# A change to a kernel

A Trainium2 kernel in raw Bass. Each change is traced through the code before it is run; then its result is given, and at the end why.

## The inputs

From the reference program:

~~~python
D_MODEL = 1024
BATCH = 1
SEQ = 512
DEPTH = 2
GRID_W = 64
CTX_LEN = 256
HEAD_DIM = 64
BRANCH_W = 256
N_BRANCH = 4
A_Q_HEADS = 4
A_KV_HEADS = 2
D_Q_HEADS = 4
D_KV_HEADS = 2
FNET_GROUPS = 4
SGU_GROUPS = 4
GROUP_W = 64
CHUNK = 128
Q_BLOCK = 128
WINDOW = 128
ROPE_BASE = 10000.0
EPS = 1e-6
KV_W = 128
IN_SIZES = (BRANCH_W, KV_W, KV_W, BRANCH_W,
            BRANCH_W, KV_W, KV_W, BRANCH_W,
            BRANCH_W, BRANCH_W,
            BRANCH_W, BRANCH_W, BRANCH_W)
IN_W = 9 * BRANCH_W + 4 * KV_W
CHUNK_2 = 64
ROPE_THETA = 10000.0
NORM_EPS = 1e-6
F32 = jnp.float32
SSM_HEAD_DIM = 64
SSM_HEADS = D_MODEL // SSM_HEAD_DIM
SSM_INNER = SSM_HEADS * SSM_HEAD_DIM
SSM_STATE = 128
SSM_GROUPS = 2
CONV_WIDTH = 4
SSM_CONV_CH = SSM_INNER + 2 * SSM_GROUPS * SSM_STATE
DIFF_HEAD_DIM = 64
DIFF_HEADS = D_MODEL // (2 * DIFF_HEAD_DIM)
DIFF_WIDTH = DIFF_HEADS * 2 * DIFF_HEAD_DIM
EVEN_SIZES = (SSM_INNER, SSM_CONV_CH, SSM_HEADS, DIFF_WIDTH, DIFF_WIDTH, DIFF_WIDTH)
def setup_inputs(seed=0):
    out = dict(first_inputs(seed))
    for name, value in second_inputs(seed + 1).items():
        if name != "x":
            out[name + "_2"] = value
    return out
def setup_inputs(seed=0):
    import zlib
    import numpy as np
    out = dict(_drawn_inputs(seed))
    spreads = {}
    factors = {'ctx': 3.239,
     'norm_w': 6.703,
     'qn_a': 8.0,
     'kn_a': 8.0,
     'qn_d': 8.0,
     'kn_d': 8.0,
     'sink_d': 8.0,
     'b_sp': 8.0,
     'b_merge': 8.0,
     'norm_mix_2': 20.873,
     'ev_conv_b_2': 58.688,
     'ev_d_skip_2': 200.0,
     'ev_gate_norm_2': 64.0,
     'ev_subln_2': 64.0,
     'od_lam_re_2': 64.0,
     'od_lam_im_2': 37.272,
     'od_log_step_2': 42.32,
     'od_b_re_2': 54.544,
     'od_b_im_2': 54.12,
     'od_c_re_2': 53.008,
     'od_c_im_2': 54.224,
     'od_d_skip_2': 64.0,
     'od_b_glu_2': 200.0,
     'od_q_norm_2': 200.0,
     'od_kv_norm_2': 200.0,
     'norm_ffn_2': 34.674,
     'norm_final_2': 186.497,
     'ev_lambdas_2': 3.704}
    for name, (base, spread) in spreads.items():
        noise = np.random.default_rng([zlib.crc32(name.encode()), seed]).standard_normal(out[name].shape)
        drawn = base * np.exp(spread * noise) if base else spread * noise
        out[name] = jnp.asarray(drawn.astype(out[name].dtype))
    for name, factor in factors.items():
        out[name] = (out[name] * factor).astype(out[name].dtype)
    return out
~~~

## The kernel

This version passes the check below. Parts that the changes do not touch are left out, as marked.

~~~python
import concourse.bass as bass
from concourse import mybir
from contextlib import ExitStack
import numpy as np
F32 = mybir.dt.float32
I32 = mybir.dt.int32
F32R = mybir.dt.float32r
ACT = mybir.ActivationFunctionType
ALU = mybir.AluOpType
AX = mybir.AxisListType
P = 128
D = 1024
KD = D // P
SEQ = 512
CTX = 256
TOK = SEQ + CTX
# ... lines 17 to 19 left out
PANEL = 256
EPS = 1e-6
NEG = -3.0e38
BANK = 512
ARENA = 53120
FFN = 2816
KF = FFN // P
HALVES = (12, 10)
SSM_HEADS = 16
NCH = SEQ // P
S5G = 32
S5J = 8
S5K = SEQ // S5J
# ... lines 33 to 42 left out
        self.at, self.n = {}, 0
# ... lines 44 to 54 left out
PACK2 = Pack([("ones", 128), ("ident", 128), ("norm_mix", 16), ("norm_ffn", 16), ("norm_final", 8),
# ... lines 56 to 61 left out
def win_jobs(l):
    tiles = TILES if l == 0 else XT_TILES
    jobs = []
    for panel, kind in enumerate(WIN_KINDS):
        if kind in ("q", "z", "u"):
            jobs += [(panel, kind, m, "dve" if kind == "q" else "act") for m in range(2)]
        elif kind == "kv":
            jobs += [(panel, "k", 0, "dve")]
            jobs += [(panel, "vt", t, "dve") for t in range(TILES)]
        else:
            jobs += [(panel, kind, t, "dve" if kind == "f" else "act") for t in range(tiles)]
    return jobs
# ... lines 74 to 80 stand in the diff
    jobs = win_jobs(0)
    p = jobs[n][0]
    odd = [j for j in range(1, len(jobs), 2) if jobs[j][0] == p]
# ... lines 84 to 99 left out
PANEL0, JOB0, DONE, SPLITS, IS_SPLIT = {}, {}, [], [], []
# ... lines 101 to 129 left out
def build(nc, xt, ctxt, cvec, pack1, pack_c, w_fnet, w_ada, w_in, w_br, w_merge, w_out,
          pos, pack2, s5_bc, ev_w_in, ev_w_out, od_w_in, w_glu, w_uq, w_ukv, od_w_out, ffn_gate, ffn_up, ffn_down, out):
    ctx = ExitStack()
    with ctx:
        def sem(name):
            return ctx.enter_context(nc.semaphore(name))
        psum = ctx.enter_context(nc.psum_tensor("psum", [P, 8 * BANK], F32))
# ... lines 137 to 150 left out
        def take(*shape, at=None):
            if at is None:
                at = where[0]
                where[0] += -(-int(np.prod(shape)) // 16) * 16
            return place(at, shape, F32)
        def parts(*shape, at):
            return [place(start, shape, F32R) for start in at]
        xT = take(KD, TOK)
# ... lines 159 to 197 left out
        ada_first = [take(KD, PANEL, at=h_at + n * 2048) for n in range(6)] + [take(KD, PANEL, at=gate_at + n * 2048) for n in range(2)]
        sq1, rs1, ts1 = take(2, TOK, at=mrg_at), take(TOK, at=mrg_at + 2 * TOK), take(2, TOK, at=mrg_at + 3 * TOK)
# ... lines 200 to 205 left out
        pk2_at = (ARENA - PACK2.n) // 16 * 16
        pk2 = take(PACK2.n, at=pk2_at)
        def c2(name, *shape):
            a, n = PACK2.at[name]
            ap = pk2[:, a:a + n]
            if len(shape) > 1:
                names = "abcd"[:len(shape)]
                ap = ap.rearrange(f"p ({' '.join(names)}) -> p {' '.join(names)}",
                                  **{x: s for x, s in zip(names[1:], shape[1:])})
            return ap
# ... lines 216 to 218 left out
        A = h_at + 2 * KD * SEQ
        S = A + 16384
        sq2, rs2, ts2 = take(2, SEQ, at=S), take(SEQ, at=S + 1024), take(2, SEQ, at=S + 1536)
# ... lines 222 to 247 left out
        hid_parts = parts(HALVES[0], SEQ, at=(A, A + HALVES[0] * SEQ))
# ... lines 249 to 251 left out
        cq = take(3, SEQ, at=A + 2048)
        ckv = take(2, SEQ, at=A + 3584)
        sbc = take(4, S5G, 16, at=A + 4608)
# ... lines 255 to 260 stand in the diff
        yg = take(4, SEQ, at=A + 15616)
        yc = take(4, SEQ, at=A + 17664)
        qm, km = take(MLAH, SEQ, at=A + 6656), take(MLAH, SEQ, at=A + 10752)
        Tm = take(S5J, S5G, 16, at=h_at)
        ublk = take(S5G, S5K, at=h_at + 4096)
# ... lines 266 to 269 left out
        ysb = take(S5J, S5G, 16, at=w_at)
        sq3, rs3 = take(2, SEQ, at=w_at), take(SEQ, at=w_at + 1024)
        pr_mla = (take(2, 2, SEQ, at=w_at), take(2, SEQ, at=w_at + 2048))
        powers = take(4, S5J, S5G, at=w_at + 4096)
        tw = take(2, S5G, 16, at=w_at + 5120)
        r8 = take(S5G, S5K, at=w_at + 4096)
        k7 = take(SEQ, at=w_at + 6144)
        kr, cosm, sinm = (take(SEQ, at=w_at + 6656 + n * SEQ) for n in range(3))
        assert max(A + 19712, S + 3072) <= pk2_at
        NORM_AT = {name: (sq1, rs1, ts1) if name in ("l0", "l1") else (sq3, rs3, None) if name in ("q", "kv") else (sq2, rs2, ts2)
                   for name, _ in NORMS}
        u_dram = nc.dram_tensor("u_steps", (SEQ, SEQ), F32, kind="Internal").ap()
        ident, ones = c1("ident"), c1("ones")
        ident2, ones2 = c2("ident"), c2("ones")
# ... lines 284 to 290 stand in the diff
        gemm_done = sem("gemm_done")
        done = {e: sem(f"stage_done_{e}") for e in ("pe", "act", "dve")}
        ada_loaded = [sem(f"ada_loaded{n}") for n in range(ADA_FIRST // 2)]
# ... lines 294 to 299 left out
        act_order, dve_order = sem("act_order"), sem("dve_order")
        silu_ready = sem("silu_ready")
# ... lines 302 to 341 left out
        sub_squared = sem("sub_squared")
        sub_summed = sem("sub_summed")
        sub_var = sem("sub_var")
# ... lines 345 to 351 stand in the diff
        wt_copied = sem("wt_copied")
        wt_turned = sem("wt_turned")
        u_loaded = sem("u_loaded")
# ... lines 355 to 379 left out
        sin_ready = sem("sin_ready")
        lam_dot = sem("lam_dot")
        angle_ready = sem("angle_ready")
        y_high = sem("y_high")
        sub_std = sem("sub_std")
# ... lines 385 to 395 stand in the diff
        maxed3 = sem("maxed3")
        pos_loaded = sem("pos_loaded")
        hid_ready = sem("hid_ready")
# ... lines 399 to 403 left out
        def stage_end(me, eng, count=[]):
            count.append(me)
            n = count.count(me)
            eng.drain().then_inc(done[me], 1)
# ... lines 408 to 428 left out
        def _(sp):
            sp.dma_start(sil, cvec).then_inc(c_loaded, 16)
            ada_q = [PANEL0[f"ada.{p}"] + j for p, n in enumerate(ADA_AFTER) for j in range(n)]
            def free(q):
                if q >= 2 and IS_SPLIT[q - 2]:
                    sp.wait_ge(panel_split, SPLITS[q - 2])
                elif q - 2 in ada_q:
                    sp.wait_ge(ada_weighed, ADA_BY_DVE + ada_q.index(q - 2) + 1)
                elif q >= 2:
                    sp.wait_ge(gemm_done, DONE[q - 2])
            def stream(stage, src, k, n, iters):
# ... lines 440 to 444 left out
                with sp.Fori(1, iters) as i:
                    for s in range(2):
                        if IS_SPLIT[q0]:
                            sp.wait_ge(panel_split, i * 2 + (SPLITS[q0 + s] - 2))
                        else:
                            sp.wait_ge(gemm_done, i * per + (DONE[q0 + s] - per))
# ... lines 451 to 457 left out
            sp.dma_start(xT[:, :, 0:SEQ], xt).then_inc(x_loaded, 16)
            sp.dma_start(xT[:, :, SEQ:TOK], ctxt).then_inc(x_loaded, 16)
            sp.dma_start(pk1, pack1).then_inc(pack_loaded, 16)
            ada_v = w_ada.rearrange("l (k p) n -> p l k n", p=P)
            for n in range(8):
                sp.dma_start(ada_first[n], ada_v[:, 0, :, n * PANEL:(n + 1) * PANEL]).then_inc(ada_loaded[n // 2], 16)
            sp.wait_ge(fnet_zeroed, 1)
            for l in range(DEPTH):
# ... lines 466 to 472 stand in the diff
                    q = PANEL0[f"win{l}.{p}"]
                    load_panel(q, slot_view(q % 2, KD, PANEL), win_v[:, :, p * PANEL:(p + 1) * PANEL])
                    if l == 0:
# ... lines 476 to 486 left out
                def merge_turn(i, first):
# ... lines 488 to 490 left out
                    for r in range(4):
                        if not first:
                            sp.wait_ge(gemm_done, i * 8 + (JOB0[f"merge{l}"] + 2 * r - 6))
# ... lines 494 to 553 left out
        def _(pe):
# ... lines 555 to 567 left out
            def product(dst, weights, moving, k_tiles=KD, start=True, stop=True, each=None):
                for k in range(k_tiles):
                    if each:
                        each(k)
                    mm(dst, weights(0, k), moving(0, k), start=start and k == 0, stop=False)
                    mm(dst, weights(0, k), moving(1, k), start=False, stop=False)
                    last = mm(dst, weights(1, k), moving(0, k), start=False, stop=stop and k == k_tiles - 1)
                return last
# ... lines 576 to 599 left out
            def win(l):
# ... lines 601 to 604 left out
                for n, (p, kind, m, _) in enumerate(jobs):
# ... lines 606 to 624 left out
                    last.then_inc(gemm_done, 1)
# ... lines 626 to 641 left out
            def attention(l):
                units = attention_units(l)
                base = UNITS0[l]
                def scores(u):
                    b, t, h = units[u]
                    first, n_x, _ = unit_keys(b, t)
                    if u >= 2:
                        pe.wait_ge(exped, base + u - 1)
# ... lines 650 to 656 left out
                def turn_output(g):
                    pe.wait_ge(o_scaled, base + 4 * g + 4)
# ... lines 659 to 662 left out
                def turn(u):
                    b, t, h = units[u]
                    pe.wait_ge(exped, base + u + 1)
                    if u >= 1:
                        pe.wait_ge(turned_copied, base + l + u)
                    if u >= 6 and u % 4 == 2:
                        turn_output((u - 6) // 4)
                    for j in range(len(unit_keys(b, t)[2])):
                        last = nc.tensor.transpose(psum[:, 4 * BANK + j * P:4 * BANK + (j + 1) * P],
                                                   prob[:, u % 2, j * P:(j + 1) * P], ident)
                    last.then_inc(turned, 1)
                def mix(u):
                    b, t, h = units[u]
                    blocks = unit_keys(b, t)[2]
                    pe.wait_ge(turned_copied, base + l + u + 1)
                    if u >= 2:
                        pe.wait_ge(o_scaled, base + u - 1)
# ... lines 680 to 684 left out
                for u in range(len(units) + 3):
                    if u < len(units):
                        scores(u)
                    if 0 <= u - 2 < len(units):
                        turn(u - 2)
                    if u >= 3:
                        mix(u - 3)
# ... lines 692 to 697 stand in the diff
                                  start=True, stop=True)
                last.then_inc(fnet_w, 1)
                pe.wait_ge(cs_loaded, 16 * (l + 1))
                for pr in range(2):
                    for c in range(2):
                        o = (2 * pr + c) * BANK
# ... lines 704 to 713 left out
                for pr in range(2):
                    pe.wait_ge(dft_copied, 2 * l + pr + 1)
# ... lines 716 to 732 left out
            def merge(l):
                q0 = PANEL0[f"merge{l}"]
                width = TOK if l == 0 else SEQ
                def turn(i, first):
                    for r in range(4):
                        w = split_ready(q0 + r, i=i * 4)
                        for m in range(2):
# ... lines 740 to 755 left out
                            last.then_inc(gemm_done, 1)
# ... lines 757 to 759 left out
            def wout(l):
                q0 = PANEL0[f"wout{l}"]
                def turn(i, first):
                    for s in range(2):
                        w = split_ready(q0 + s, i=i * 2)
                        for m in range(2):
                            n = 2 * s + m
                            if not first:
                                pe.wait_ge(wout_added, i * 4 + (8 * l + n - 3))
                            elif n == 0:
                                pe.wait_ge(mrg_split, KD * (l + 1))
                            o = n * 2 * BANK
                            weights = lambda part, k: w[part][:, k, m * P:(m + 1) * P]
                            last = product(psum[:, o:o + SEQ], weights, lambda part, k: mrg_parts[part][:, k, 0:SEQ])
                            if l == 0:
                                last = product(psum[:, o + SEQ:o + TOK], weights, lambda part, k: mrg_parts[part][:, k, SEQ:TOK])
                            last.then_inc(gemm_done, 1)
# ... lines 777 to 783 stand in the diff
                    pe.wait_ge(silu_ready, 1)
                    for n in range(ADA_FIRST // 2):
                        pe.wait_ge(ada_loaded[n], 32)
                        last = ada_job(2 * n, ada_first[2 * n])
# ... lines 788 to 812 left out
            def split_job(bank, w, m, src, k_tiles=KD, start=True, stop=True, each=None):
                return product(psum[:, bank * BANK:(bank + 1) * BANK], lambda part, k: w[part][:, k, m:m + P],
                               lambda part, k: src[part][:, k, :], k_tiles, start, stop, each)
            h_of = lambda k: hT[:, k, 0:SEQ]
            def ev_zx():
                q0 = PANEL0["ev_zx"]
                for n in range(20):
# ... lines 820 to 826 left out
                    split_job(n % 6, w, (n % 2) * P, h2_parts, each=norm_tile(2) if n == 0 else None).then_inc(gemm_done, 1)
# ... lines 828 to 886 left out
            def ev_qkv():
# ... lines 888 to 894 left out
                for n in range(16):
# ... lines 896 to 899 left out
                    split_job(n % 4, w, (n % 2) * P, h2_parts).then_inc(gemm_done, 1)
# ... lines 901 to 904 left out
                for n in range(16):
# ... lines 906 to 914 left out
                    last.then_inc(gemm_done, 1)
            def diff_attention():
# ... lines 917 to 927 left out
                def turn(u):
                    h, i = units[u]
                    pe.wait_ge(p2_weighted, u + 1)
                    if u >= 2:
                        pe.wait_ge(p2T_ready, u - 1)
                    for j in range(i + 1):
                        o = (4 + u % 2) * BANK + j * P
                        last = nc.tensor.transpose(psum[:, o:o + P], pr_diff[0][:, u % 2, 0, j * P:(j + 1) * P], ident2)
                    last.then_inc(turned2, 1)
# ... lines 937 to 952 left out
            def ev_out():
# ... lines 954 to 958 left out
                for s in range(2):
                    for i in range(4):
                        w = split_ready(q0 + 4 * s + i)
                        for m in range(2):
# ... lines 963 to 966 left out
                            split_job(2 * i + m, w, m * P, (y_parts, od_parts)[s], start=s == 0, stop=s == 1).then_inc(gemm_done, 1)
            def ffn_up_(n, h):
                q0 = PANEL0[f"up{n}{h}"]
                base = KF * n + h * HALVES[0]
                def turn(i, first):
                    for s in range(2):
                        w = split_ready(q0 + s, i=i * 2)
                        for m in range(2):
                            if not first:
                                pe.wait_ge((gate_silu, hid_raw)[s], i * 2 + (base + m - 1))
                            fresh = norm_tile(3 + n) if first and h == 0 and s == 0 and m == 0 else None
                            split_job(2 * s + m, w, m * P, h2_parts, each=fresh).then_inc(gemm_done, 1)
                turn(0, True)
                with pe.Fori(1, HALVES[h] // 2) as i:
# ... lines 981 to 996 stand in the diff
                    if n % 2 == 0:
                        cols_n = PANEL if n < 8 else 160
                        w = slot_view(ready(q0 + n // 2), KD, cols_n)
                    if n >= 8:
                        pe.wait_ge(od_ready, n - 7)
                    if n < 9:
                        feature_job(n % 8, w, (n % 2) * P, h_of).then_inc(gemm_done, 1)
                    else:
                        for k in range(KD):
                            last = mm(psum[64:96, BANK:2 * BANK], w[:, k, P:P + 32], hT[:, k, 0:SEQ], start=k == 0, stop=k == KD - 1)
                        last.then_inc(gemm_done, 1)
                pe.wait_ge(od_ready, 10)
                mm(psum[64:96, 2 * BANK:3 * BANK], c2("swap_mla")[64:96, 64:96], kr[64:96, :], start=True, stop=True).then_inc(kr_swapped, 1)
            def s5_weights():
# ... lines 1011 to 1020 left out
            def s5_states():
# ... lines 1022 to 1027 left out
                for turn in range(2):
                    pe.wait_ge(s5_rot_ready, turn + 1)
# ... lines 1030 to 1033 left out
            def s5_outputs():
# ... lines 1035 to 1050 left out
            def od_low():
# ... lines 1052 to 1058 left out
                for h in range(MLAH):
# ... lines 1060 to 1063 left out
                    feature_job(h % 4, w, (h % 4) * 96, lambda k: cq[:, k, :], 96, 3).then_inc(gemm_done, 1)
# ... lines 1065 to 1068 left out
                for n in range(12):
# ... lines 1070 to 1074 left out
                    if n < 8:
                        feature_job(b, w, n * P, lambda k: ckv[:, k, :], 64, 2).then_inc(gemm_done, 1)
# ... lines 1077 to 1082 left out
            def mla():
# ... lines 1084 to 1091 left out
                def turn(u):
                    h, i = units[u]
                    pe.wait_ge(p3_weighted, u + 1)
                    if u >= 2:
                        pe.wait_ge(p3T_ready, u - 1)
                    for j in range(i + 1):
                        o = (4 + u % 2) * BANK + j * P
                        last = nc.tensor.transpose(psum[:, o:o + P], pr_mla[0][:, u % 2, 0, j * P:(j + 1) * P], ident2)
                    last.then_inc(turned3, 1)
# ... lines 1101 to 1120 left out
            def od_out_():
                q0 = PANEL0["od_out"]
                def turn(i, first):
                    for s in range(2):
                        w = slot_view(turn_ready(q0 + s, i), KD, PANEL)
                        for m in range(2):
                            n = 2 * s + m
                            if not first:
                                pe.wait_ge(odout_added, i * 4 + (n - 3))
                            feature_job(n, w, m * P, lambda k: yc[:, k, :] if k < 4 else yd[:, k - 4, :]).then_inc(gemm_done, 1)
# ... lines 1131 to 1143 left out
        def _(act):
# ... lines 1145 to 1149 left out
            def norm(name, src, width):
                b, k_tiles = NORM0[name], dict(NORMS)[name]
                sq, rs, _ = NORM_AT[name]
# ... lines 1153 to 1199 left out
            def attention(l):
                units = attention_units(l)
                base = UNITS0[l]
# ... lines 1203 to 1244 left out
            def merge(l):
                width = TOK if l == 0 else SEQ
                bm = c1("b_merge", DEPTH, 4, KD)
                def turn(i, first):
                    for r in range(4):
                        for m in range(2):
                            n = 2 * r + m
                            act.wait_ge(gemm_done, i * 8 + (JOB0[f"merge{l}"] + n + 1))
                            if n >= 2 or not first:
                                act.wait_ge(merge_used, i * 8 + (32 * l + n - 1))
                            o = m * 4 * BANK
                            f(gs[:, m, 0:width], psum[:, o:o + width], ACT.Sigmoid,
                              bias=bm[:, l, r, bass.ds(i * 2 + m, 1)]).then_inc(gate_sig, 1)
# ... lines 1258 to 1298 left out
            def ssd_heads():
# ... lines 1300 to 1306 left out
                def decays(h):
# ... lines 1308 to 1310 left out
                    for c in range(NCH):
                        last = f(em[:, h % 2, c * P:(c + 1) * P], tm[:, h % 2, c * P:(c + 1) * P], ACT.Exp,
                                 bias=nacsT[:, c * 16 + h:c * 16 + h + 1])
# ... lines 1314 to 1319 left out
            def sin_cos(sin, cos):
                order(f(cos, ang, ACT.Abs))
                f(sin, ang, ACT.Sin)
                f(cos, cos, ACT.Sin, scale=-1.0, bias=c2("half_pi")).then_inc(sin_ready, 1)
            def ev_qkv():
                act.wait_ge(lam_dot, 1)
                order(f(lamw[:, 2:4], lamw[:, 0:2], ACT.Exp))
                act.wait_ge(angle_ready, 1)
                sin_cos(sind, cosd)
                for n in range(16):
                    act.wait_ge(gemm_done, JOB0["ev_qk"] + n + 1)
# ... lines 1331 to 1333 left out
                for n in range(16):
                    act.wait_ge(gemm_done, JOB0["ev_v"] + n + 1)
                    t, p = n % 4, n // 4
                    f(vd[:, t, p * PANEL:(p + 1) * PANEL], psum[:, t * BANK:t * BANK + PANEL], ACT.Copy).then_inc(v_ready, 1)
            def soft2(streams, scale, scored_max, turned_s, mixed_s, p_sem, pT_sem):
# ... lines 1339 to 1366 left out
            def subln():
                r = vd.rearrange("p c n -> p (c n)")
                for h in range(9):
                    if h < 8:
                        if h >= 2:
                            act.wait_ge(sub_summed, h - 1)
                        f(sq2[:, h % 2, 0:SEQ], qk2[:, h, :], ACT.Square).then_inc(sub_squared, 1)
# ... lines 1374 to 1379 left out
            def ffn_up_(n, h):
                base = KF * n + h * HALVES[0]
                def turn(i, first):
                    for m in range(2):
                        act.wait_ge(gemm_done, i * 4 + (JOB0[f"up{n}{h}"] + m + 1))
                        if not first:
                            act.wait_ge(hid_raw, i * 2 + (base + m - 1))
                        f(sg[:, m, :], psum[:, m * BANK:(m + 1) * BANK], ACT.Silu).then_inc(gate_silu, 1)
                    for m in range(2):
                        act.wait_ge(hid_raw, i * 2 + (base + m + 1))
                        f(hid_parts[0][:, bass.ds(i * 2 + m, 1), :].rearrange("p o n -> p (o n)"), th[:, m, :], ACT.Copy).then_inc(hid_high, 1)
# ... lines 1391 to 1396 stand in the diff
                    act.wait_ge(normed_ready, KD * i + k + 1)
                    f(h2_parts[0][:, k, :], ts2[:, k % 2, :], ACT.Copy).then_inc(h_high, 1)
# ... lines 1399 to 1412 stand in the diff
                    if n < 4:
                        f(uT[:, n, :].rearrange("p (j k) -> p j k", j=S5J), src.rearrange("p (k j) -> p j k", j=S5J), ACT.Copy).then_inc(od_ready, 1)
                    elif n < 7:
# ... lines 1416 to 1420 left out
            def s5_weights():
# ... lines 1422 to 1425 left out
            def s5_states():
# ... lines 1427 to 1430 left out
            def s5_outputs():
# ... lines 1432 to 1438 left out
            def od_low():
                for h in range(MLAH):
                    act.wait_ge(gemm_done, JOB0["od_low"] + h + 1)
                    f(qm[0:96, h, :], psum[0:96, (h % 4) * BANK:(h % 4 + 1) * BANK], ACT.Copy).then_inc(qm_raw, 1)
                for n in range(12):
                    act.wait_ge(gemm_done, JOB0["od_low"] + 8 + n + 1)
# ... lines 1445 to 1449 left out
            def glu():
                for m in range(4):
                    act.wait_ge(gemm_done, JOB0["glu"] + m + 1)
                    f(uT[:, m, :], psum[:, m * BANK:(m + 1) * BANK], ACT.Sigmoid, bias=c2("b_glu")[:, m:m + 1]).then_inc(glu_sig, 1)
            xs = lambda name: lambda: norm(name, xT, SEQ)
# ... lines 1455 to 1461 stand in the diff
                stage()
                stage_end("act", act)
        @block.vector
# ... lines 1465 to 1471 stand in the diff
                order(v.tensor_tensor(ada.rearrange("p l s k a -> p (l s k) a")[:, t0:t1_, :],
                                      psum[:, o:o + 2 * (t1_ - t0)].rearrange("p (m a) -> p m a", a=2),
                                      c1("b_ada")[:, t0:t1_].unsqueeze(2).broadcast_to([P, t1_ - t0, 2]), ALU.add))
            def weigh(w, j):
# ... lines 1476 to 1491 left out
            def norm_scale(l):
                order(v.scalar_tensor_tensor(out=asc[:, l], in0=ada[:, l, 1], scalar=1.0,
                                             in1=c1("norm_w", DEPTH, KD)[:, l, :].unsqueeze(2).broadcast_to([P, KD, 2]),
                                             op0=ALU.add, op1=ALU.mult))
            def norm(name, width, dim):
# ... lines 1497 to 1513 stand in the diff
                    norm_scale(0)
                def low(k):
                    dve.wait_ge(shifted, KD * l + k + 1)
                    for a, (lo, hi) in enumerate(((0, SEQ), (SEQ, TOK))):
                        last = v.scalar_tensor_tensor(out=h_parts[1][:, k, lo:hi], in0=ts1[:, k % 2, lo:hi], scalar=ada[:, l, 0, k, a:a + 1],
# ... lines 1519 to 1530 left out
            def split_merged(l):
                width = TOK if l == 0 else SEQ
                for k in range(KD):
                    dve.wait_ge(mrg_high, KD * l + k + 1)
                    v.tensor_tensor(mrg_parts[1][:, k, 0:width], mrg[:, k, 0:width], mrg_parts[0][:, k, 0:width].bitcast(F32),
                                    ALU.subtract).then_inc(mrg_split, 1)
            def win(l):
                at = -1
                for n, (p, kind, m, e) in enumerate(win_jobs(l)):
# ... lines 1540 to 1547 left out
                    dve.wait_ge(gemm_done, JOB0[f"win{l}.0"] + n + 1)
# ... lines 1549 to 1559 left out
                if l == 0:
                    dve.wait_ge(win_free["act"], sum(1 for j in win_jobs(0) if j[3] == "act"))
                    dve.wait_ge(ada_summed, ADA_BY_DVE + sum(ADA_AFTER))
# ... lines 1563 to 1594 left out
            def attention(l):
                units = attention_units(l)
                base = UNITS0[l]
                def maxes(u):
                    b, t, h = units[u]
                    first, n_x, blocks = unit_keys(b, t)
# ... lines 1601 to 1626 left out
                def gates(g, u):
                    b, t, _ = units[4 * g]
# ... lines 1629 to 1659 left out
            def merge(l):
                width = TOK if l == 0 else SEQ
                def turn(i):
                    for r in range(4):
                        for m in range(2):
                            n = 2 * r + m
                            dve.wait_ge(gate_sig, i * 8 + (32 * l + n + 1))
                            y = psum[:, (m * 4 + 2) * BANK:(m * 4 + 2) * BANK + width]
                            acc = mrg[:, bass.ds(i * 2 + m, 1), 0:width].rearrange("p o n -> p (o n)")
                            if r == 0:
                                v.tensor_tensor(acc, gs[:, m, 0:width], y, ALU.mult).then_inc(merge_used, 1)
                            else:
                                v.tensor_tensor(tmp[:, m, 0:width], gs[:, m, 0:width], y, ALU.mult).then_inc(merge_used, 1)
                                dve.wait_ge(merge_used, i * 8 + (32 * l + n + 1))
                                if r > 1:
                                    dve.wait_ge(merge_added, i * 6 + (24 * l + 2 * (r - 2) + m + 1))
                                v.tensor_tensor(acc, acc, tmp[:, m, 0:width], ALU.add).then_inc(merge_added, 1)
# ... lines 1677 to 1736 left out
            def angles(inv):
                dve.wait_ge(pos_loaded, 16)
                order(v.tensor_copy(ang, posi.bitcast(I32)))
                order(v.tensor_scalar(ang, ang, inv, None, ALU.mult))
                reduce_angle(ang, cnt)
# ... lines 1742 to 1832 left out
            def soft2(streams, scale, scored_s, max_s, p_s, weight_s, turned_s, mixed_s, used_s):
# ... lines 1834 to 1839 left out
                def maxes(u):
# ... lines 1841 to 1847 left out
                    v.tensor_scalar(c, c, -scale, None, ALU.mult).then_inc(max_s, 1)
# ... lines 1849 to 1876 left out
            def subln():
# ... lines 1878 to 1882 left out
                for h in range(9):
# ... lines 1884 to 1889 left out
                    if h >= 1:
                        dve.wait_ge(od_high, h)
                        v.tensor_tensor(od_parts[1][:, h - 1, :], qk2[:, h - 1, :], od_parts[0][:, h - 1, :].bitcast(F32), ALU.subtract).then_inc(od_split, 1)
                for n in range(KD):
                    dve.wait_ge(gemm_done, JOB0["ev_out"] + KD + n + 1)
                    v.tensor_tensor(xT[:, n, 0:SEQ], psum[:, n * BANK:(n + 1) * BANK], xT[:, n, 0:SEQ], ALU.add)
            def residual(stage, per, banks, signal, iters):
                with dve.Fori(0, iters) as i:
                    for n in range(banks):
                        dve.wait_ge(gemm_done, i * per + (JOB0[stage] + n + 1))
                        x = xT[:, bass.ds(i * banks + n, 1), 0:SEQ].rearrange("p o n -> p (o n)")
                        v.tensor_tensor(x, psum[:, n * BANK:(n + 1) * BANK], x, ALU.add).then_inc(signal, 1)
            def ffn_up_(n, h):
                base = KF * n + h * HALVES[0]
                tile = lambda part, i, m: hid_parts[part][:, bass.ds(i * 2 + m, 1), :].rearrange("p o n -> p (o n)")
                def turn(i):
                    for m in range(2):
                        dve.wait_ge(gate_silu, i * 2 + (base + m + 1))
                        dve.wait_ge(gemm_done, i * 4 + (JOB0[f"up{n}{h}"] + 2 + m + 1))
                        v.tensor_tensor(th[:, m, :], sg[:, m, :], psum[:, (2 + m) * BANK:(3 + m) * BANK], ALU.mult).then_inc(hid_raw, 1)
                    for m in range(2):
                        dve.wait_ge(hid_high, i * 2 + (base + m + 1))
                        v.tensor_tensor(tile(1, i, m), th[:, m, :], tile(0, i, m).bitcast(F32), ALU.subtract).then_inc(hid_ready, 1)
# ... lines 1913 to 1923 stand in the diff
                dve.wait_ge(s5_step, 1)
                order(tt(S(1), c2("lam_re"), S(0), ALU.mult))
                order(tt(S(2), c2("lam_im"), S(0), ALU.mult))
                reduce_angle(S(2), S(7))
                dve.drain().then_inc(s5_arg, 1)
                dve.wait_ge(s5_phase, 1)
# ... lines 1930 to 1936 left out
                order(tt(S(12), S(10), c2("lam_re"), ALU.mult))
                order(tt(S(13), S(9), c2("lam_im"), ALU.mult))
                order(tt(S(12), S(12), S(13), ALU.add))
                mul(14, 12, 11)
                order(tt(S(12), S(9), c2("lam_re"), ALU.mult))
# ... lines 1942 to 1947 stand in the diff
                order(ts(sbc[:, 2], sbc[:, 2], cols[:, 20:21], None, ALU.mult))
                def by_factor(re_out, im_out, re, im, c, s, t_a, t_b):
                    order(tt(t_a, re, c, ALU.mult))
                    order(tt(t_b, im, s, ALU.mult))
                    order(tt(re_out, t_a, t_b, ALU.subtract))
# ... lines 1953 to 1968 left out
                wide = lambda c, n: powers[:, c, n, :].unsqueeze(2).broadcast_to([P, S5G, 16])
                for n in range(S5J):
                    order(tt(tw[:, 0], sbc[:, 0], wide(2, n), ALU.mult))
                    order(tt(tw[:, 1], sbc[:, 1], wide(3, n), ALU.mult))
                    order(tt(W[:, :, S5J - 1 - n, :], tw[:, 0], tw[:, 1], ALU.add))
                    order(tt(tw[:, 0], sbc[:, 2], wide(0, n), ALU.mult))
                    order(tt(tw[:, 1], sbc[:, 3], wide(1, n), ALU.mult))
                    order(tt(V[:, :, n, :], tw[:, 0], tw[:, 1], ALU.subtract))
                order(ts(sinm, sinm, c2("sign16"), None, ALU.mult))
                dve.wait_ge(kr_swapped, 1)
                r = slice(64, 96)
                order(tt(tw.rearrange("p a g h -> p (a g h)")[r, 0:SEQ], psum[r, 2 * BANK:3 * BANK], sinm[r], ALU.mult))
                order(tt(kr[r], kr[r], cosm[r], ALU.mult))
                order(tt(kr[r], kr[r], tw.rearrange("p a g h -> p (a g h)")[r, 0:SEQ], ALU.add))
# ... lines 1983 to 2013 stand in the diff
                flat = lambda a: a.rearrange("p g k -> p (g k)")
                tt = v.tensor_tensor
                rot = psum[:, 4 * BANK:8 * BANK].rearrange("p (g k) -> p g k", g=S5G)
                dve.wait_ge(s5_rotated, 1)
                order(tt(zz, s_in, ct, ALU.mult))
# ... lines 2019 to 2026 left out
            def s5_outputs():
# ... lines 2028 to 2061 left out
        def _(pool):
            g = nc.gpsimd
            g.memset(wf, 0.0).then_inc(fnet_zeroed, 1)
            g.memset(zero, 0.0).then_inc(zeroed, 1)
            pool.wait_ge(zeroed, 1)
            def split(s, n, raw_slot, loads, number):
                raw, high, low = ring[:, raw_slot, 0:n], w_parts[0][:, s, 0:n], w_parts[1][:, s, 0:n]
                pool.wait_ge(panel_loaded[raw_slot], loads)
                g.tensor_tensor(high, raw, zero.broadcast_to([P, n]), ALU.add).then_inc(panel_high, 1)
                pool.wait_ge(panel_high, number)
                g.tensor_tensor(low, raw, high.bitcast(F32), ALU.subtract).then_inc(panel_split, 1)
            def splits(stage, n, count):
# ... lines 2074 to 2077 left out
                for t in range(2):
                    if used:
                        pool.wait_ge(gemm_done, DONE[used[t]])
                    split((number - 1 + t) % 2, n, *panel(q0 + t), number + t)
                even = count - count % 2
                with pool.Fori(1, even // 2) as i:
                    for t in range(2):
                        q = q0 + t
                        pool.wait_ge(gemm_done, i * (2 * per) + (DONE[q] - 2 * per))
                        split((number - 1 + t) % 2, n, q % 2, i * 16 + panel(q)[1], i * 2 + (number + t))
                if count % 2:
                    q = q0 + even
                    pool.wait_ge(gemm_done, DONE[q - 2])
# ... lines 2091 to 2146 left out
def tables1(i):
# ... lines 2148 to 2154 left out
    c2, s2 = dft(CTX)
# ... lines 2156 to 2177 left out
def tables2(i):
# ... lines 2179 to 2187 left out
    inv_mla = np.zeros(P, np.float32)
    inv_mla[64:96] = np.tile(inv(16), 2)
    sign16 = np.zeros(P, np.float32)
    sign16[64:96] = np.repeat([-1, 1], 16)
    sel = np.zeros((P, 16, P), np.float32)
    for h in range(16):
        sel[h, h] = 1
# ... lines 2195 to 2248 left out
~~~

## The check

Each version is built for the chip and then run in the instruction-level simulator with its race detector on. The run must end, and the outputs must be finite and agree with the reference within bounds. A version can fail by a data race, a semaphore race, a deadlock, NaN or inf, wrong values, a read of memory that it has not written, or a refusal by the build. The simulator fills memory that was never written with NaN and refuses most reads of bytes that still belong to an earlier tile.

## Change 1, to the kernel above

~~~diff
--- before.py
+++ after.py
@@ -74,7 +74,7 @@
 def per_panel(jobs, panels):
     return [sum(1 for j in jobs if j[0] == p) for p in range(panels)]
 ADA_FIRST = 8
-ADA_AFTER = [2] * 7 + [1] * 2 + [0] * 2
+ADA_AFTER = [0, 2, 2, 2, 2, 3, 3, 2, 0, 0, 0]
 ADA_GROUP = [[ADA_FIRST + sum(ADA_AFTER[:p]) + j for j in range(n)] for p, n in enumerate(ADA_AFTER)]
 ADA_BY_DVE = ADA_FIRST // 2
 def ada_at(n):
@@ -255,6 +255,7 @@
         W = take(S5G, S5J, 16, at=A + 6656)
         V = take(S5G, S5J, 16, at=A + 10752)
         s5v = take(24, S5G, at=A + 14848)
+        phase_tmp = take(2, S5G * S5K // 2, at=pk2_at + -(-PACK2.at["sel"][0] // 16) * 16)
         ct, st = take(S5G, S5K, at=A + 15616), take(S5G, S5K, at=A + 17664)
         zz = take(S5G, S5K, at=A + 6656)
         z2 = take(S5G, S5K, at=A + 8704)
@@ -284,7 +285,7 @@
         c_loaded = sem("c_loaded")
         x_loaded = sem("x_loaded")
         pack_loaded = sem("pack_loaded")
-        fnet_zeroed = sem("fnet_zeroed")
+        fnet_zeroed, fnet_loaded = sem("fnet_zeroed"), sem("fnet_loaded")
         panel_loaded = [sem("panel_loaded0"), sem("panel_loaded1")]
         br_loaded = [sem(f"br_loaded{r}") for r in range(4)]
         out_stored = sem("out_stored")
@@ -345,7 +346,6 @@
         od_split = sem("od_split")
         gate_silu = sem("gate_silu")
         hid_raw = sem("hid_raw")
-        down_added = sem("down_added")
         od_ready = sem("od_ready")
         kr_swapped = sem("kr_swapped")
         k7_summed = sem("k7_summed")
@@ -385,11 +385,11 @@
         sub_scaled = sem("sub_scaled")
         od_high = sem("od_high")
         hid_high = sem("hid_high")
-        normed_ready = sem("normed_ready")
-        h_high = sem("h_high")
         s5_step = sem("s5_step")
         s5_arg = sem("s5_arg")
         s5_phase = sem("s5_phase")
+        normed_ready = sem("normed_ready")
+        h_high = sem("h_high")
         s5_skipped = sem("s5_skipped")
         glu_sig = sem("glu_sig")
         maxed2 = sem("maxed2")
@@ -466,7 +466,7 @@
                 for pr in range(2):
                     for g in range(2):
                         sp.dma_start(wf[64 * g:64 * g + 64, l, pr, 64 * g:64 * g + 64],
-                                     w_fnet[l, 2 * pr + g]).then_inc(pack_loaded, 16)
+                                     w_fnet[l, 2 * pr + g]).then_inc(fnet_loaded, 16)
             for l in range(DEPTH):
                 win_v = w_in[l].rearrange("(k p) n -> p k n", p=P)
                 for p in range(11):
@@ -692,6 +692,7 @@
                 pe.wait_ge(turned_copied, base + l + len(units))
                 turn_output(len(units) // 4 - 1).then_inc(turned, 1)
             def fourier(l):
+                pe.wait_ge(fnet_loaded, 16 * 8)
                 for pr in range(2):
                     for c, m in enumerate(("cos_c", "nsin_c")):
                         last = mm(psum[:, 7 * BANK + (2 * pr + c) * P:7 * BANK + (2 * pr + c + 1) * P], c1(m), wf[:, l, pr, :],
@@ -777,7 +778,7 @@
                 turn(0, True)
                 with pe.Fori(1, 2) as i:
                     turn(i, False)
-            pe.wait_ge(pack_loaded, 16 * 9)
+            pe.wait_ge(pack_loaded, 16)
             for l in range(DEPTH):
                 norm(f"l{l}", TOK)
                 if l == 0:
@@ -981,16 +982,13 @@
                     turn(i, False)
             def ffn_down_(n, h):
                 q0 = PANEL0[f"down{n}{h}"]
-                base = KD * (2 * n + h)
-                def turn(i, first):
+                def turn(i):
                     for m in range(2):
                         w = split_ready(q0 + m, HALVES[h], P, i * 2)
-                        if not first:
-                            pe.wait_ge(down_added, i * 2 + (base + m - 1))
-                        split_job(m, w, 0, hid_parts, HALVES[h]).then_inc(gemm_done, 1)
-                turn(0, True)
-                with pe.Fori(1, KD // 2) as i:
-                    turn(i, False)
+                        product(psum[:, bass.ds(i * 2 * BANK + m * BANK, BANK)], lambda part, k: w[part][:, k, :],
+                                lambda part, k: hid_parts[part][:, k, :], HALVES[h]).then_inc(gemm_done, 1)
+                with pe.Fori(0, KD // 2) as i:
+                    turn(i)
             def od_in():
                 q0 = PANEL0["od_in"]
                 for n in range(10):
@@ -1391,6 +1389,15 @@
                 turn(0, True)
                 with act.Fori(1, HALVES[h] // 2) as i:
                     turn(i, False)
+            def s5_factors():
+                order(f(s5v[:, 0, :], c2("log_step"), ACT.Exp))
+                act.drain().then_inc(s5_step, 1)
+                act.wait_ge(s5_arg, 1)
+                f(s5v[:, 3, :], s5v[:, 1, :], ACT.Exp)
+                f(s5v[:, 4, :], s5v[:, 1, :], ACT.Exp, scale=8.0)
+                order(f(s5v[:, 6, :], s5v[:, 2, :], ACT.Abs))
+                f(s5v[:, 5, :], s5v[:, 2, :], ACT.Sin)
+                f(s5v[:, 6, :], s5v[:, 6, :], ACT.Sin, scale=-1.0, bias=c2("half_pi")).then_inc(s5_phase, 1)
             def split_norm(name, i):
                 norm(name, xT, SEQ)
                 for k in range(KD):
@@ -1399,14 +1406,6 @@
             def od_in():
                 act.wait_ge(angle_ready, 2)
                 sin_cos(sinm, cosm)
-                order(f(s5v[:, 0, :], c2("log_step"), ACT.Exp))
-                act.drain().then_inc(s5_step, 1)
-                act.wait_ge(s5_arg, 1)
-                f(s5v[:, 3, :], s5v[:, 1, :], ACT.Exp)
-                f(s5v[:, 4, :], s5v[:, 1, :], ACT.Exp, scale=8.0)
-                order(f(s5v[:, 6, :], s5v[:, 2, :], ACT.Abs))
-                f(s5v[:, 5, :], s5v[:, 2, :], ACT.Sin)
-                f(s5v[:, 6, :], s5v[:, 6, :], ACT.Sin, scale=-1.0, bias=c2("half_pi")).then_inc(s5_phase, 1)
                 for n in range(10):
                     act.wait_ge(gemm_done, JOB0["od_in"] + n + 1)
                     src = psum[:, (n % 8) * BANK:(n % 8 + 1) * BANK]
@@ -1455,7 +1454,7 @@
             nothing = lambda: None
             for stage in (lambda: (split_norm("mix0", 0), ev_zx()), ssd_prep, nothing, ssd_heads, lambda: norm("gate", xbc, SEQ), ev_qkv,
                           lambda: soft2(2, 0.125, maxed2, turned2, mixed2, p2_ready, p2T_ready), subln,
-                          lambda: (split_norm("ffn0", 1), ffn_up_(0, 0)), nothing, lambda: ffn_up_(0, 1), nothing, xs("mix1"), od_in, s5_weights, s5_states, s5_outputs,
+                          lambda: (split_norm("ffn0", 1), ffn_up_(0, 0)), nothing, lambda: ffn_up_(0, 1), s5_factors, xs("mix1"), od_in, s5_weights, s5_states, s5_outputs,
                           lambda: norm("q", cq, SEQ), lambda: norm("kv", ckv, SEQ), od_low,
                           lambda: soft2(1, 96 ** -0.5, maxed3, turned3, mixed3, p3_ready, p3T_ready), glu, nothing,
                           lambda: (split_norm("ffn1", 2), ffn_up_(1, 0)), nothing, lambda: ffn_up_(1, 1), nothing, xs("final")):
@@ -1465,7 +1464,7 @@
         def _(dve):
             v = nc.vector
             order = Order(dve, dve_order)
-            dve.wait_ge(pack_loaded, 16 * 9)
+            dve.wait_ge(pack_loaded, 16)
             dve.wait_ge(x_loaded, 32)
             def modulation(p0, p1, o):
                 t0, t1_ = 2 * p0, 2 * p1
@@ -1497,17 +1496,16 @@
                 b, k_tiles = NORM0[name], dict(NORMS)[name]
                 n = NORMI[name]
                 rs = NORM_AT[name][1]
-                if name == "l0":
-                    dve.wait_ge(silu_ready, 1)
-                    for j in range(ADA_BY_DVE):
-                        dve.wait_ge(ada_loaded[j], 32)
-                        weigh(ada_first[2 * j + 1], j)
                 dve.wait_ge(summed, b + k_tiles)
                 v.tensor_scalar(rs[:, 0:width], psum[:, 0:width], 1.0 / dim, EPS, ALU.mult, ALU.add).then_inc(var_ready, 1)
                 dve.wait_ge(std_ready, n + 1)
                 order(v.reciprocal(rs[:, 0:width], rs[:, 0:width]))
             def scale(l):
                 if l == 0:
+                    dve.wait_ge(silu_ready, 1)
+                    for j in range(ADA_BY_DVE):
+                        dve.wait_ge(ada_loaded[j], 32)
+                        weigh(ada_first[2 * j + 1], j)
                     dve.wait_ge(ada_first_done, 1)
                     dve.wait_ge(ada_summed, ADA_BY_DVE)
                     modulation(0, ADA_FIRST, 7 * BANK + 64)
@@ -1913,11 +1911,7 @@
                         dve.wait_ge(hid_ready, i * 2 + (base + m + 1))
                 with dve.Fori(0, HALVES[h] // 2) as i:
                     turn(i)
-            def ffn_down_(n, h):
-                residual(f"down{n}{h}", 2, 2, down_added, KD // 2)
-            def od_in():
-                angles(c2("inv_mla"))
-                dve.drain().then_inc(angle_ready, 1)
+            def s5_factors():
                 S = lambda n: s5v[:, n, :]
                 tt, ts = v.tensor_tensor, v.tensor_scalar
                 mul = lambda o, a, b: order(tt(S(o), S(a), S(b), ALU.mult))
@@ -1942,6 +1936,41 @@
                 order(tt(S(13), S(10), c2("lam_im"), ALU.mult))
                 order(tt(S(12), S(12), S(13), ALU.subtract))
                 mul(15, 12, 11)
+                order(v.tensor_copy(S(18), S(6)))
+                order(v.tensor_copy(S(19), S(5)))
+                def square():
+                    order(tt(S(20), S(18), S(18), ALU.mult))
+                    order(tt(S(21), S(19), S(19), ALU.mult))
+                    order(tt(S(22), S(18), S(19), ALU.mult))
+                    order(tt(S(18), S(20), S(21), ALU.subtract))
+                    order(v.tensor_scalar(S(19), S(22), 2.0, None, ALU.mult))
+                for _ in range(3):
+                    square()
+                order(v.memset(ct[:, :, 0:1], 1.0))
+                order(v.memset(st[:, :, 0:1], 0.0))
+                n = 1
+                while n < S5K:
+                    by = lambda a: S(a).unsqueeze(2).broadcast_to([P, S5G, n])
+                    t_a, t_b = (phase_tmp[:, a, 0:S5G * n].rearrange("p (g k) -> p g k", g=S5G) for a in range(2))
+                    for out_, a, b, op in ((ct, 18, 19, ALU.subtract), (st, 19, 18, ALU.add)):
+                        order(tt(t_a, ct[:, :, 0:n], by(a), ALU.mult))
+                        order(tt(t_b, st[:, :, 0:n], by(b), ALU.mult))
+                        order(tt(out_[:, :, n:2 * n], t_a, t_b, op))
+                    square()
+                    n *= 2
+            def ffn_down_(n, h):
+                if (n, h) == (0, 1):
+                    s5_factors()
+                with dve.Fori(0, KD // 2) as i:
+                    for m in range(2):
+                        dve.wait_ge(gemm_done, i * 2 + (JOB0[f"down{n}{h}"] + m + 1))
+                        x = xT[:, bass.ds(i * 2 + m, 1), 0:SEQ].rearrange("p o n -> p (o n)")
+                        v.tensor_tensor(x, psum[:, bass.ds(i * 2 * BANK + m * BANK, BANK)], x, ALU.add)
+            def od_in():
+                angles(c2("inv_mla"))
+                dve.drain().then_inc(angle_ready, 1)
+                S = lambda n: s5v[:, n, :]
+                tt, ts = v.tensor_tensor, v.tensor_scalar
                 dve.wait_ge(sbc_loaded, 16)
                 order(ts(cols[:, 20:21], c2("sgn_c"), -1.0, None, ALU.mult))
                 order(ts(sbc[:, 1], sbc[:, 1], c2("sgn_c"), None, ALU.mult))
@@ -1983,31 +2012,6 @@
             def s5_weights():
                 dve.wait_ge(k7_summed, 1)
                 v.tensor_copy(k7, psum[:, 0:BANK]).then_inc(k7_ready, 1)
-                S = lambda n: s5v[:, n, :]
-                tt = v.tensor_tensor
-                order(v.tensor_copy(S(18), S(6)))
-                order(v.tensor_copy(S(19), S(5)))
-                def square():
-                    order(tt(S(20), S(18), S(18), ALU.mult))
-                    order(tt(S(21), S(19), S(19), ALU.mult))
-                    order(tt(S(22), S(18), S(19), ALU.mult))
-                    order(tt(S(18), S(20), S(21), ALU.subtract))
-                    order(v.tensor_scalar(S(19), S(22), 2.0, None, ALU.mult))
-                for _ in range(3):
-                    square()
-                order(v.memset(ct[:, :, 0:1], 1.0))
-                order(v.memset(st[:, :, 0:1], 0.0))
-                n = 1
-                while n < S5K:
-                    by = lambda a: S(a).unsqueeze(2).broadcast_to([P, S5G, n])
-                    t_a = powers.rearrange("p c j g -> p (c j g)")[:, 0:S5G * n].rearrange("p (g k) -> p g k", g=S5G)
-                    t_b = tw.rearrange("p a g h -> p (a g h)")[:, 0:S5G * n].rearrange("p (g k) -> p g k", g=S5G)
-                    for out_, a, b, op in ((ct, 18, 19, ALU.subtract), (st, 19, 18, ALU.add)):
-                        order(tt(t_a, ct[:, :, 0:n], by(a), ALU.mult))
-                        order(tt(t_b, st[:, :, 0:n], by(b), ALU.mult))
-                        order(tt(out_[:, :, n:2 * n], t_a, t_b, op))
-                    square()
-                    n *= 2
                 order(v.tensor_copy(r8, s5v[:, 4, :].unsqueeze(2).broadcast_to([P, S5G, S5K])))
                 order(v.memset(r8[:, :, 0:1], 0.0))
             def s5_states():
~~~

### Trace

1. Hunks in order.
- `ADA_AFTER` becomes `[0,2,2,2,2,3,3,2,0,0,0]`.
- New view `phase_tmp`, 2 x 1024 floats, at the rounded offset of `sel` in `pk2`.
- New semaphore `fnet_loaded`; `down_added` is dropped; `normed_ready` and `h_high` are declared later.
- The `wf` loads increment `fnet_loaded`; `fourier` waits for `16 * 8`.
- PE and DVE wait for `pack_loaded` at 16.
- PE `ffn_down_` writes bank 2i+m and loses its waits.
- ACT gains a stage `s5_factors`, taken out of `od_in`.
- DVE moves `weigh` from `norm` into `scale`.
- DVE `s5_factors` now also builds `ct` and `st`, ahead of the down(0,1) residual. `ffn_down_` reads the dynamic banks. `od_in` and `s5_weights` shrink.

2. `ADA_AFTER`: the old sum is 14 + 2 = 16, and the new one is 8 + 6 + 2 = 16, each over 11 entries. Uses such as `ADA_BY_DVE + sum(ADA_AFTER)` keep their total of 20. `ada_q` is rebuilt from the same table, so `free` follows it. The last line of `ada_at` and the PE side of the background jobs are left out; nothing printed contradicts three jobs after panels 5 and 6.

3. `fnet_loaded`: the loops over l, pr and g give 2 x 2 x 2 = 8 DMAs, each worth 16, so 128. The wait `16 * 8` is the full count. The Trainium skill's DMA page says that only the full increment means the data has landed; with the total of all eight required, no partial count satisfies it. The memset of `wf` precedes them through `sp.wait_ge(fnet_zeroed, 1)`. The first matmul on `wf` stands after the new wait. Closed.

4. `pack_loaded`: only the load of `pk1` is still printed as incrementing it, so 16 is its full value. PE and DVE both wait for 16. ACT's opening lines are left out, so a wait there cannot be judged. `wf` is used in `fourier`, behind its own semaphore.

5. `weigh` in `scale`: could PE and DVE wait on each other? PE runs `norm("l0")` first and supplies `summed`; DVE no longer holds `norm` back for the weighing. After that PE takes `silu_ready` and `ada_loaded`, while DVE takes the same and weighs. `modulation` still stands behind `ada_first_done` and `ada_summed`. The weigh scratch address is left out. No cycle appears in the printed lines.

6. PE down: for i = 0 the banks are 0 and 1, for i = 1 banks 2 and 3, for i = 3 banks 6 and 7. Each bank is written once per stage. Does DVE touch a bank that PE is writing? DVE waits for `i * 2 + (JOB0 + m + 1)`, thus for job 2i+m, and reads bank 2i+m; PE is by then in a later bank. The PSUM page asks for different banks, and they are. Starting bank 0 afresh rests on the stage ends, whose remote waits are in left-out lines, as the old code's first turn did. Offsets end at 3 x 1024 + 512 + 512 = 4096 = 8 banks. The width of 512 floats is one bank. Each pair of products touches different xT rows.

7. Handshake of `s5_factors`: ACT computes `S(0)` and drains into `s5_step`; DVE waits for 1, makes the arguments and drains into `s5_arg`; ACT makes slots 3, 4, 5 and 6 and increments `s5_phase`; DVE waits. ACT stands in the stage after `ffn_up_(0, 1)`, the same stage as down(0,1). PE meanwhile needs nothing from DVE. No deadlock.

8. Loop of the tables: `S5K` = 512 / 8 = 64, `S5G` = 32. Trips have n = 1, 2, 4, 8, 16, 32. The first uses 32 floats of each temporary, a middle trip (n = 8) 256, the last 32 x 32 = 1024. That fits each row of `phase_tmp`. `sel` is 2048 floats wide and the rounding can push the view up to 15 floats past it; the offset of `sel` and what follows it are left out. `sel` belongs to the ssd head work, which is over by then.

9. Where do the moved tables live from down(0,1) until `s5_states`? `s5v` is A+14848 to A+15616. `ct` is A+15616 to A+17664. `st` is A+17664 to A+19712. `hid_parts` ends at A + 2 x 6144 = A+12288, so down(0,1) itself reads nothing of them.

10. A stage between is `xs("mix1")`. `NORM_AT` gives every name outside l0, l1, q and kv the triple `(sq2, rs2, ts2)`. With `S = A + 16384`, `sq2` is A+16384 to A+17408, `rs2` is A+17408 to A+17920, and `ts2` begins at A+17920. So `sq2` lies wholly inside `ct`, and `rs2` covers the last 256 floats of `ct` and the first 256 of `st`.

11. Does mix1 write them? DVE's printed `norm` runs `v.tensor_scalar(rs[:, 0:width], psum...)` and `order(v.reciprocal(rs...))` with `rs = NORM_AT[name][1]` = `rs2`, width 512. ACT's `norm` takes `sq, rs, _ = NORM_AT[name]`, the squares' scratch. The writes are stages after the table build, so they are later overwrites, not concurrent ones, given the stage ends.

12. Is the table rebuilt? The old build stood in DVE `s5_weights`, after mix1; that block is removed. What remains there is `k7` and `r8`. `s5_states` reads `order(tt(zz, s_in, ct, ALU.mult))`. Groups 28 to 31 of `ct` (floats 1792 to 2047) and groups 0 to 3 of `st` now hold 1/rms, and groups 12 to 27 of `ct` hold squares of x. The bytes are written and finite, so no NaN fill follows.

13. Other moved reads: `s5v` slots 3 to 15 lie below `sq2` and survive mix1. `powers` and `tw` stay in `od_in`, unused by the moved loop.

14. Weighing: the certain fault is the loss of `ct` and part of `st` to the mix1 norm scratch. It is ordered by stages, hence no race, and it puts squares and reciprocals where cosines and sines belong in the S5 state scan. Finite but wrong results are forecast. The left-out startup waits and the spill of `phase_tmp` are lesser risks.

Verdict before the run: it gives wrong values (chance of passing: 7 in 100).

### Result

The version failed with a data race.

~~~text
RaceCondition: Single-core race (core 0)
READ(columns17920_135) without proper synchronization with prior op WRITE(columns17920_135) which is Activation instruction #796, but this READ is only synchronized with Activation instructions through #794.
Prior Instruction I-13413 : ACT Activation wait:S[act_order]>=8 out=[dt.float32@columns17920_135_set:[[512, 128], [1, 512]]] in=[dt.float32@columns19072_92_set:[[512, 128], [1, 512]], 0, 1, 0] func=ActivationFunctionType.Sin 
Current Instruction I-18126 : DVE TensorScalarPtr wait:S[dve_order]>=1057 out=[dt.float32@columns17920_135_set:[[512, 128], [1, 512]]] in=[dt.float32@columns17920_135_set:[[512, 128], [1, 512]], dt.float32@columns49168_50_set+299:[[3946, 128], [1, 1]]] op0=AluOpType.mult reverse0=False op1=AluOpType.bypass reverse1=False apply_transpose=False is_tensor_scalar_addr=False is_scalar_tensor_tensor=False is_tensor_tensor_scan=False negate_second_output=False  update:S[dve_order]++1
~~~

## Trying a fix

DVE instruction I-18126 multiplies `sinm` by `sign16`; ACT's I-13413, #796, wrote `sinm` from `ang` in `sin_cos(sinm, cosm)`. DVE is ordered only through ACT #794. Formerly DVE's `od_in` waited for `s5_step` and `s5_phase`, both raised by ACT after `sin_cos`. The change moved that handshake into `s5_factors`, two stages earlier, and `kr_swapped` is awaited only after the multiply. DVE needs `sin_ready` at 2, the second printed `sin_cos`, before any table use. Steps 10 to 12 also hold: mix1's `sq2` and `rs2` overwrite the early `ct` and `st`. Its scratch must be elsewhere; `sq3` and `rs3` at `w_at` keep the early build. The split weights there are spent, and `od_in` already reuses that region.

~~~diff
--- before.py
+++ after.py
@@ -278,5 +278,5 @@
         kr, cosm, sinm = (take(SEQ, at=w_at + 6656 + n * SEQ) for n in range(3))
         assert max(A + 19712, S + 3072) <= pk2_at
-        NORM_AT = {name: (sq1, rs1, ts1) if name in ("l0", "l1") else (sq3, rs3, None) if name in ("q", "kv") else (sq2, rs2, ts2)
+        NORM_AT = {name: (sq1, rs1, ts1) if name in ("l0", "l1") else (sq3, rs3, None) if name in ("mix1", "q", "kv") else (sq2, rs2, ts2)
                    for name, _ in NORMS}
         u_dram = nc.dram_tensor("u_steps", (SEQ, SEQ), F32, kind="Internal").ap()
@@ -1972,4 +1972,5 @@
                 S = lambda n: s5v[:, n, :]
                 tt, ts = v.tensor_tensor, v.tensor_scalar
+                dve.wait_ge(sin_ready, 2)
                 dve.wait_ge(sbc_loaded, 16)
                 order(ts(cols[:, 20:21], c2("sgn_c"), -1.0, None, ALU.mult))
~~~

The increment of `sin_ready` sits on the cosine's Sin, after the Sin that writes `sinm`, so a count of 2 covers both tables; ACT gets there after `angle_ready`, which DVE raises first, so no cycle arises. Mix1 then leaves `ct` and `st` alone. The main risk is a left-out line of mix1's scaling that names `rs2` or `ts2` directly. The rounding of `phase_tmp` past `sel` is another. Passing is somewhat more likely than not. Chance of passing: 64 in 100.

The patched version passed the check.

The run confirms both edits together, not on a chip; it tested neither alone. The wait is the edit that cures the reported race, but its place before `sbc_loaded` also orders the `W` and `V` products after `sin_cos`, which they do not need; a wait just before the `sinm` multiply would be enough. "before any table use" is too wide: `kr_swapped` covers `cosm`. "must be elsewhere" is too strong: building `ct` and `st` after mix1 also serves. "The split weights there are spent" guessed at left-out lines.

## Why change 1 failed

A read needs a wait that covers the earlier write on the other engine. The Trainium skill's big-picture page calls engines independent and unsynchronised access a real hazard. Before the change, the handshake for the `s5v` factors stood in `od_in` and protected `sinm` as well.

The second rule is that a table must not share bytes with scratch written between its build and its last read. The old build after mix1 kept it.

On a chip the order is missing, but DVE's loop of 48 operations stands between, so stale data is unlikely; not run.

The trace in hindsight. The omission is in step 7, whose finding on deadlock holds. It checked `s5_step`, `s5_arg` and `s5_phase` for deadlock only, closing with "No deadlock", and did not ask what else they had ordered. The diff showed `sin_cos(sinm, cosm)` directly above the removed ACT block, and the `sinm` multiply stayed in DVE's `od_in` above `dve.wait_ge(kr_swapped, 1)`. Listing each remaining reader after the moved waits would have exposed it. Step 13 looked at moved reads of `s5v` and did not visit `sinm`.

Steps 10 to 12 hold by the printed addresses. The patched version lacks this second fault, because it puts mix1 on `sq3` and `rs3`; no run showed its effect on the outputs. Step 14 forecast wrong values, and no step had found the race, which stops the simulator before outputs are compared; that forecast and the verdict were false for this run.

To carry over. When a block with a cross-engine handshake moves to an earlier stage, list every access that preceded its increment on the producer and every access that followed its wait on the consumer. For each dependent pair that the moved handshake no longer orders, check that another wait does, as `kr_swapped` does for `cosm`, and add one where none does.
